# A change to a kernel

A Trainium2 kernel in Tile for eight cores. Each change is traced through the code before it is run; then its result is given, and at the end why.

## The reference

~~~python
import jax, jax.numpy as jnp
from jax import lax
import numpy as np
D_MODEL = 1024
BATCH = 1
SEQ = 1024
DEPTH = 1
MIX_WIDTH = D_MODEL
HGRN_WIDTH = MIX_WIDTH // 2
CONV_WIDTH = MIX_WIDTH - HGRN_WIDTH
HGRN_HEAD_DIM = 128
HGRN_HEADS = HGRN_WIDTH // HGRN_HEAD_DIM
CONV_GROUPS = 4
CONV_GROUP_DIM = CONV_WIDTH // CONV_GROUPS
CONV_TAPS = 3
CHUNK = 64
IN_COLS = 4 * HGRN_WIDTH + 3 * CONV_WIDTH
PEER_HEADS = 8
PEER_NKEYS = 128
PEER_EXPERTS = PEER_NKEYS * PEER_NKEYS
PEER_QDIM = 256
PEER_HALF = PEER_QDIM // 2
PEER_TOPK = 16
TOKEN_BLOCK = 128
EPS = 1e-6
kernel_name = "hymba_hgrn2_shortconv_peer_adaln"
def rmsnorm(x, w):
    xf = x.astype(jnp.float32)
    y = xf * lax.rsqrt(jnp.mean(xf * xf, axis=-1, keepdims=True) + EPS)
    return (y * w.astype(jnp.float32)).astype(x.dtype)
def group_rmsnorm(x, w, groups):
    shp = x.shape
    xg = x.reshape(shp[:-1] + (groups, shp[-1] // groups))
    return rmsnorm(xg, w.reshape(groups, shp[-1] // groups)).reshape(shp)
def hgrn2_chunkwise(q, k, v, log_f):
    B, H, S, DK = q.shape
    DV = v.shape[-1]
    n = S // CHUNK
    def to_chunks(t):
        return t.reshape(B, H, n, CHUNK, t.shape[-1]).transpose(2, 0, 1, 3, 4)
    qc, kc, vc, gc = to_chunks(q), to_chunks(k), to_chunks(v), to_chunks(log_f)
    causal = jnp.tril(jnp.ones((CHUNK, CHUNK), dtype=bool))[:, :, None]
    def step(state, inp):
        qb, kb, vb, gb = inp
        b = jnp.cumsum(gb, axis=2)
        diff = b[:, :, :, None, :] - b[:, :, None, :, :]
        decay = jnp.exp(jnp.where(causal, diff, -jnp.inf))
        scores = jnp.einsum('bhtd,bhsd,bhtsd->bhts', qb, kb, decay)
        o = (jnp.einsum('bhts,bhsv->bhtv', scores, vb)
             + jnp.einsum('bhtd,bhdv->bhtv', qb * jnp.exp(b), state))
        b_last = b[:, :, -1:, :]
        new_state = (jnp.exp(b_last[:, :, 0, :])[..., None] * state
                     + jnp.einsum('bhsd,bhsv->bhdv', kb * jnp.exp(b_last - b), vb))
        return new_state, o
    s0 = jnp.zeros((B, H, DK, DV), jnp.float32)
    _, o = lax.scan(step, s0, (qc, kc, vc, gc))
    return o.transpose(1, 2, 0, 3, 4).reshape(B, H, S, DV)
def hgrn2_group(p, lb, onorm_w):
    B, S, _ = p.shape
    pf = p.astype(jnp.float32)
    q, f_raw, i, g = jnp.split(pf, 4, axis=-1)
    f = lb + (1.0 - lb) * jax.nn.sigmoid(f_raw)
    log_f = jnp.log(f)
    k = (1.0 - lb) * jax.nn.sigmoid(-f_raw)
    def heads(t):
        return t.reshape(B, S, HGRN_HEADS, HGRN_HEAD_DIM).transpose(0, 2, 1, 3)
    o = hgrn2_chunkwise(heads(q), heads(k), heads(i), heads(log_f))
    o = o.transpose(0, 2, 1, 3).reshape(B, S, HGRN_WIDTH)
    o = group_rmsnorm(o, onorm_w, HGRN_HEADS) * jax.nn.silu(g)
    return o.astype(p.dtype)
def short_conv_group(p, conv_w, onorm_w):
    b_gate, c_gate, xin = jnp.split(p, 3, axis=-1)
    u = c_gate * xin
    y = lax.conv_general_dilated(
        u, conv_w[:, None, :].astype(u.dtype), window_strides=(1,),
        padding=[(CONV_TAPS - 1, 0)], dimension_numbers=('NWC', 'WIO', 'NWC'),
        feature_group_count=CONV_WIDTH)
    y = b_gate * y
    return group_rmsnorm(y, onorm_w, CONV_GROUPS)
def peer(h, w_query, sub_keys, expert_u, expert_v):
    B, S, D = h.shape
    hb = h.reshape(B * S // TOKEN_BLOCK, TOKEN_BLOCK, D)
    def block(xb):
        T = xb.shape[0]
        q = (xb @ w_query).reshape(T, PEER_HEADS, 2, PEER_HALF)
        s = jnp.einsum('thpk,hpnk->thpn', q, sub_keys).astype(jnp.float32)
        top_s, top_i = lax.top_k(s, PEER_TOPK)
        cand_s = top_s[:, :, 0, :, None] + top_s[:, :, 1, None, :]
        cand_i = top_i[:, :, 0, :, None] * PEER_NKEYS + top_i[:, :, 1, None, :]
        best_s, best_pos = lax.top_k(cand_s.reshape(T, PEER_HEADS, PEER_TOPK * PEER_TOPK), PEER_TOPK)
        idx = jnp.take_along_axis(cand_i.reshape(T, PEER_HEADS, PEER_TOPK * PEER_TOPK), best_pos, axis=-1)
        gate = jax.nn.softmax(best_s, axis=-1)
        u = expert_u[idx]
        v = expert_v[idx]
        act = jax.nn.gelu(jnp.einsum('td,thkd->thk', xb, u).astype(jnp.float32), approximate=False)
        return jnp.einsum('thk,thkd->td', (gate * act).astype(xb.dtype), v)
    return lax.map(block, hb).reshape(B, S, D)
def setup_float32(seed: int = 0) -> dict:
    key = jax.random.key(0)
    ks = jax.random.split(key, 17)
    f32 = jnp.float32
    D = D_MODEL
    return {
        "x": jax.random.normal(ks[0], (BATCH, SEQ, D), f32),
        "c": jax.random.normal(ks[1], (BATCH, D), f32),
        "w_ada": jax.random.normal(ks[2], (DEPTH, D, 6 * D), f32) * (0.5 * D ** -0.5),
        "b_ada": jax.random.normal(ks[3], (DEPTH, 6 * D), f32) * 0.02,
        "norm1_w": 1.0 + 0.02 * jax.random.normal(ks[4], (DEPTH, D), f32),
        "w_in": jax.random.normal(ks[5], (DEPTH, D, IN_COLS), f32) * D ** -0.5,
        "hgrn_lb_logits": jax.random.normal(ks[6], (DEPTH + 1, HGRN_WIDTH), f32) * 0.5,
        "hgrn_onorm_w": 1.0 + 0.02 * jax.random.normal(ks[7], (DEPTH, HGRN_WIDTH), f32),
        "conv_w": jax.random.normal(ks[8], (DEPTH, CONV_TAPS, CONV_WIDTH), f32) * CONV_TAPS ** -0.5,
        "conv_onorm_w": 1.0 + 0.02 * jax.random.normal(ks[9], (DEPTH, CONV_WIDTH), f32),
        "w_out": jax.random.normal(ks[10], (DEPTH, MIX_WIDTH, D), f32) * MIX_WIDTH ** -0.5,
        "norm2_w": 1.0 + 0.02 * jax.random.normal(ks[11], (DEPTH, D), f32),
        "peer_w_query": jax.random.normal(ks[12], (DEPTH, D, PEER_HEADS * PEER_QDIM), f32) * D ** -0.5,
        "peer_sub_keys": jax.random.normal(ks[13], (DEPTH, PEER_HEADS, 2, PEER_NKEYS, PEER_HALF), f32) * PEER_HALF ** -0.5,
        "peer_u": jax.random.normal(ks[14], (DEPTH, PEER_EXPERTS, D), f32) * D ** -0.5,
        "peer_v": jax.random.normal(ks[15], (DEPTH, PEER_EXPERTS, D), f32),
        "final_norm_w": 1.0 + 0.02 * jax.random.normal(ks[16], (D,), f32),
    }
def reference_float32(x, c, w_ada, b_ada, norm1_w, w_in, hgrn_lb_logits, hgrn_onorm_w, conv_w,
              conv_onorm_w, w_out, norm2_w, peer_w_query, peer_sub_keys, peer_u, peer_v,
              final_norm_w):
    lower_bounds = jnp.cumsum(jax.nn.softmax(hgrn_lb_logits.astype(jnp.float32), axis=0), axis=0)
    c_act = jax.nn.silu(c)
    for l in range(DEPTH):
        mod = (c_act @ w_ada[l] + b_ada[l])[:, None, :]
        shift1, scale1, gate1, shift2, scale2, gate2 = jnp.split(mod, 6, axis=-1)
        h = rmsnorm(x, norm1_w[l]) * (1.0 + scale1) + shift1
        proj = h @ w_in[l]
        y_a = hgrn2_group(proj[..., :4 * HGRN_WIDTH], lower_bounds[l], hgrn_onorm_w[l])
        y_b = short_conv_group(proj[..., 4 * HGRN_WIDTH:], conv_w[l], conv_onorm_w[l])
        mix = jnp.concatenate([y_a, y_b], axis=-1) @ w_out[l]
        x = x + gate1 * mix
        h = rmsnorm(x, norm2_w[l]) * (1.0 + scale2) + shift2
        x = x + gate2 * peer(h, peer_w_query[l], peer_sub_keys[l], peer_u[l], peer_v[l])
    return rmsnorm(x, final_norm_w)
_drawn_inputs = setup_float32
def setup_float32(seed=0):
    import zlib
    import numpy as np
    out = dict(_drawn_inputs(seed))
    spreads = {}
    factors = {'norm1_w': 3.2,
     'hgrn_onorm_w': 51.003,
     'conv_onorm_w': 117.301,
     'final_norm_w': 26.598,
     'norm2_w': 22.288}
    for name, (base, spread) in spreads.items():
        noise = np.random.default_rng([zlib.crc32(name.encode()), seed]).standard_normal(out[name].shape)
        drawn = base * np.exp(spread * noise) if base else spread * noise
        out[name] = __import__('jax').numpy.asarray(drawn.astype(out[name].dtype))
    for name, factor in factors.items():
        out[name] = (out[name] * factor).astype(out[name].dtype)
    return out
def setup_inputs():
    return {k: jnp.asarray(v).astype(jnp.bfloat16) for k, v in setup_float32(0).items()}
def reference(**inputs):
    out = reference_float32(**{k: v.astype(jnp.float32) for k, v in inputs.items()})
    return jax.tree.map(lambda v: v.astype(jnp.bfloat16), out)
~~~

## The kernel

This version passes the check below. Parts that the changes do not touch are left out, as marked.

~~~python
from contextlib import ExitStack
from concourse import mybir, bass
BF = mybir.dt.bfloat16
F32 = mybir.dt.float32
I32 = mybir.dt.int32
U16 = mybir.dt.uint16
ALU = mybir.AluOpType
ACT = mybir.ActivationFunctionType
AX = mybir.AxisListType
RG = [list(range(8))]
EPS = 1e-6
def input_shard_spec():
    ab = ("core_a", "core_b")
    abh = ("core_a", "core_b", "hbm")
    return {
        "hgrn_lb_logits": (None, ab),
        "hgrn_onorm_w": (None, ab),
        "conv_w": (None, None, ab),
        "conv_onorm_w": (None, ab),
        "peer_w_query": (None, None, abh),
        "peer_sub_keys": (None, abh, None, None, None),
        "peer_u": (None, abh, None),
        "peer_v": (None, abh, None),
    }
def after(tc, later, earlier, sync=False):
    cls = mybir.DependencyClass.Sync if sync else mybir.DependencyClass.NoSync
    tc.add_manual_dep(later.ins, earlier.ins.name, mybir.DependencyInfo(cls, mybir.DependencyReason.DATA), reason="order")
def exchange(tc, out, in_, pattern, rearrange=False):
    with tc.collective(replica_groups=RG, shared_outs=[out], sems=1) as cc:
        (sem,) = cc.sems
        kw = {"rearrange": pattern} if rearrange else {"repeat": pattern}
        inc = cc.remote_dma_broadcast_einops(out, in_, remote_sem=sem, **kw)
        cc.wait_inc(sem, inc, acquire=[out])
AG = "R p f -> S p R f"
A2A = "R p S f -> S p R f"
def kernel(tc, ins, outs):
    nc = tc.nc
    V, S, G, T = nc.vector, nc.scalar, nc.gpsimd, nc.tensor
    pid = nc.partition_id()
    head = pid // 2
    half = pid % 2
    slot = pid * half
    def act(out, in_, f, **kw):
        return S.activation(out, in_, f, **kw)
    P = tc.sbuf_pool(name="persist", bufs=1)
    PS = tc.psum_pool(name="ps", bufs=1)
    with P as per, PS as psp, ExitStack() as regions:
        EN = mybir.EngineType
        regions.enter_context(tc.manual_schedule(engines={EN.PE, EN.DVE, EN.Activation}))
        def bank(dt=F32, shape=(128, 512), tag="A", bufs=5):
            return psp.tile(list(shape), dt, name="bk" + tag, tag=tag, bufs=bufs)
        def tbank(shape, dt):
            return psp.tile(list(shape), dt, name="tb", tag="T", bufs=3)
        identf = per.tile([128, 128], F32, name="identf")
        ident = per.tile([128, 128], BF, name="ident")
        ones = per.tile([128, 128], BF, name="ones")
        onesf = per.tile([128, 128], F32, name="onesf")
        iota0 = per.tile([128, 128], BF, name="iota0")
        iota1 = per.tile([128, 128], BF, name="iota1")
        iotai = per.tile([128, 4, 128], I32, name="iotai")
# ... lines 61 to 63 left out
        G.affine_select(out=identf[:], in_=onesf[:], pattern=[[-1, 128]], compare_op=ALU.is_equal,
                        fill=0.0, base=0, channel_multiplier=1)
        G.affine_select(out=ident[:], in_=ones[:], pattern=[[-1, 128]], compare_op=ALU.is_equal,
                        fill=0.0, base=0, channel_multiplier=1)
# ... lines 68 to 70 left out
        epst = per.tile([128, 2], F32, name="epst")
        V.memset(epst[:, 0:1], 1024 * EPS)
        V.memset(epst[:, 1:2], 128 * EPS)
        def rsqrt(out, in_, col):
            act(out, in_, ACT.Ln, bias=epst[:, col:col + 1])
            act(out, out, ACT.Exp, scale=-0.5)
        UT = [per.tile([128, 8, 128], BF, name=f"UT{e}", tag=f"uv{e}") for e in range(16)]
        wq = per.tile([128, 8, 256], BF, name="wq")
        keysT = per.tile([128, 2, 128], BF, name="keysT")
        vT1 = per.tile([128, 10], F32, name="vT1")
        vT = per.tile([128, 33], F32, name="vT")
        modA = per.tile([128, 8, 2], F32, name="modA")
        modB = per.tile([128, 8, 4], F32, name="modB")
        a2 = per.tile([128, 8], F32, name="a2")
        g2bc = per.tile([128, 1024], F32, name="g2bc")
        fwg = per.tile([128, 256], F32, name="fwg")
        blk = per.tile([128, 128], F32, name="blk")
        x1T = per.tile([128, 8, 128], F32, name="x1T")
        h2T = per.tile([128, 2, 8, 64], BF, name="h2T")
        with tc.sbuf_pool(name="front", bufs=1) as fr:
            vec1 = fr.tile([10, 128], BF, name="vec1")
            vecs = fr.tile([33, 128], BF, name="vecs")
            wadaA = fr.tile([128, 8, 256], BF, name="wadaA")
            wadaB = fr.tile([128, 8, 512], BF, name="wadaB", tag="wb")
            xh = fr.tile([128, 4, 1024], BF, name="xh", tag="xh")
            win = fr.tile([128, 8, 7, 128], BF, name="win")
            xo = fr.tile([128, 1024], BF, name="xo")
            keys = fr.tile([128, 2, 128], BF, name="keys")
            wout = fr.tile([128, 8, 1024], BF, name="wout")
            r128 = lambda ap: ap.rearrange("o (r c) -> (o r) c", c=128)
            wa = ins["w_ada"][0].rearrange("(k p) n -> p k n", p=128)
            S.dma_start(out=vec1[0:8, :], in_=r128(ins["c"][:, :]))
            S.dma_start(out=vec1[8:10, :], in_=r128(ins["b_ada"][:, bass.ds(pid * 256, 256)]))
            for q in range(2):
                nc.sync.dma_start(out=wadaA[:, 4 * q:4 * q + 4, :], in_=wa[:, 4 * q:4 * q + 4, bass.ds(pid * 256, 256)])
            for t in range(4):
                nc.sync.dma_start(out=xh[:, t, :], in_=ins["x"][0, bass.ds(half * 512 + t * 128, 128), :])
            vecB = fr.tile([4, 128], BF, name="vecB")
            for lo_, n_, src in ((0, 8, r128(ins["norm1_w"][:, :])), (8, 8, r128(ins["norm2_w"][:, :])),
                                 (16, 2, ins["hgrn_lb_logits"][:, :]), (18, 1, ins["hgrn_onorm_w"][:, :]),
                                 (19, 3, ins["conv_w"][0]), (22, 1, ins["conv_onorm_w"][:, :]),
                                 (23, 8, ins["final_norm_w"][:].rearrange("(r c) -> r c", c=128))):
                nc.sync.dma_start(out=vecs[lo_:lo_ + n_, :], in_=src)
            nc.sync.dma_start(out=vecB[:], in_=r128(ins["b_ada"][:, bass.ds(2048 + pid * 512, 512)]))
            queue = []
            def paced(out, in_, depth):
                d = nc.sync.dma_start(out=out, in_=in_)
                if len(queue) >= depth:
                    after(tc, d, queue[-depth], sync=True)
                queue.append(d)
                return d
            def late_loads(gate):
                for b in (1, 2, 0, 5, 6, 4, 3):
                    src = ins["w_in"][0, :, bass.ds(head * 128 + 512 * b, 128)]
                    d = nc.sync.dma_start(out=win[:, :, b, :], in_=src.rearrange("(k p) c -> p k c", p=128))
                    after(tc, d, gate, sync=True)
                    queue.append(d)
                for q in range(4):
                    paced(wadaB[:, 2 * q:2 * q + 2, :], wa[:, 2 * q:2 * q + 2, bass.ds(2048 + pid * 512, 512)], 4)
                wo = ins["w_out"][0].rearrange("(k p) d -> p k d", p=128)
                for q in range(8):
                    paced(wout[:, q, :], wo[:, q, :], 4)
            def last_loads(gate):
                for s in range(2):
                    d = paced(xo[64 * s:64 * s + 64, :], ins["x"][0, bass.ds(pid * 64 + 512 * s, 64), :], 3)
                    after(tc, d, gate, sync=True)
                ustage = []
                for e in range(16):
                    u = fr.tile([128, 1024], BF, name="ust", tag="ust", bufs=5)
                    paced(u[:], ins["peer_u"][0, e * 128:(e + 1) * 128, :], 3)
                    ustage.append(u)
                    if e == 7:
                        paced(wq[:], ins["peer_w_query"][0].rearrange("(k p) n -> p k n", p=128), 3)
                        paced(keys[:], ins["peer_sub_keys"][0, 0].rearrange("z n k -> n z k"), 3)
                return ustage
            tv1 = tbank([128, 10], BF)
            T.transpose(tv1[:], vec1[:], ident[0:10, 0:10])
            V.tensor_copy(vT1[:], tv1[:])
            cact = fr.tile([128, 8], BF, name="cact")
            ce = fr.tile([128, 8], F32, name="ce")
# ... lines 151 to 154 left out
            def modulation(w, cols, bias, out):
                mp = bank(shape=(128, cols), tag="T", bufs=3)
                for n in range(cols):
                    for k in range(8):
                        T.matmul(mp[:, n:n + 1], lhsT=w[:, k, n * 128:(n + 1) * 128], rhs=cact[:, k:k + 1],
                                 start=(k == 0), stop=(k == 7))
                mine = fr.tile([128, cols], F32, name=f"mine{cols}")
                gate = V.tensor_add(mine[:], mp[:], bias)
                exchange(tc, out, mine[:], AG)
                return gate
            ss = fr.tile([128, 4], F32, name="ss")
            rs = fr.tile([128, 4], F32, name="rs")
            junk = fr.tile([128, 1024], BF, name="junk")
            junk2 = fr.tile([128, 1024], BF, name="junk2")
            hi = fr.tile([128, 4, 128], BF, name="hi")
            lo = fr.tile([128, 4, 128], BF, name="lo")
            dg = fr.tile([128, 4, 128], F32, name="dg")
            def sumsq(t):
                if t % 2 == 0:
                    act(junk[:], xh[:, t, :], ACT.Square, accum_out=ss[:, t:t + 1])
                else:
                    V.scalar_tensor_tensor(junk2[:], xh[:, t, :], 1.0, xh[:, t, :], op0=ALU.mult, op1=ALU.mult, accum_out=ss[:, t:t + 1])
            def scales(t):
                rsqrt(rs[:, t:t + 1], ss[:, t:t + 1], 0)
                V.tensor_scalar(dg[:, t, :], identf[:], rs[:, t:t + 1], 32.0, op0=ALU.mult, op1=ALU.mult)
                V.tensor_copy(hi[:, t, :], dg[:, t, :])
                V.tensor_sub(lo[:, t, :], dg[:, t, :], hi[:, t, :])
# ... lines 182 to 193 left out
            tv = tbank([128, 31], BF)
            T.transpose(tv[:], vecs[0:31, :], ident[0:31, 0:31])
            V.tensor_copy(vT[:, 0:31], tv[:])
            a1 = fr.tile([128, 8], F32, name="a1")
            V.scalar_tensor_tensor(a1[:], modfA[:, 8:16], 1.0, vT[:, 0:8], op0=ALU.add, op1=ALU.mult)
            hT = fr.tile([128, 8, 512], BF, name="hT")
            for d in range(8):
                pt = bank()
                for t in range(4):
                    o = pt[:, t * 128:(t + 1) * 128]
                    w = xh[:, t, d * 128:(d + 1) * 128]
                    T.matmul(o, lhsT=w, rhs=hi[:, t, :], start=True, stop=False)
                    T.matmul(o, lhsT=w, rhs=lo[:, t, :], start=False, stop=True)
                if d % 2:
                    V.tensor_scalar(hT[:, d, :], pt[:], a1[:, d:d + 1], modfA[:, d:d + 1], op0=ALU.mult, op1=ALU.add)
                else:
                    act(hT[:, d, :], pt[:], ACT.Identity, scale=a1[:, d:d + 1], bias=modfA[:, d:d + 1])
            regions.close()
            regions.enter_context(tc.manual_schedule(engines={EN.PE}))
            lbd = fr.tile([128, 2], F32, name="lbd")
            V.tensor_sub(lbd[:, 0:1], vT[:, 17:18], vT[:, 16:17])
            V.tensor_sub(lbd[:, 1:2], vT[:, 16:17], vT[:, 17:18])
            act(lbd[:, 0:2], lbd[:, 0:2], ACT.Exp)
            V.tensor_scalar(lbd[:, 0:2], lbd[:, 0:2], 1.0, None, op0=ALU.add)
            V.reciprocal(lbd[:, 0:2], lbd[:, 0:2])
            lb, oml = lbd[:, 0:1], lbd[:, 1:2]
            won = fr.tile([128, 2], F32, name="won")
            r128f = float(128.0 ** 0.5)
            V.tensor_scalar(won[:, 0:1], vT[:, 18:19], r128f, None, op0=ALU.mult)
            V.tensor_scalar(won[:, 1:2], vT[:, 22:23], r128f, None, op0=ALU.mult)
            scanm = fr.tile([128, 8, 64], F32, name="scanm")
            V.memset(scanm[:], 1.0)
            V.memset(scanm[:, :, 0:1], 0.0)
            cmask = fr.tile([128, 64], F32, name="cmask")
            for z in range(2):
                G.affine_select(out=cmask[64 * z:64 * z + 64, :], in_=onesf[64 * z:64 * z + 64, 0:64], pattern=[[1, 64]],
                                compare_op=ALU.is_ge, fill=0.0, base=0, channel_multiplier=-1)
            def project(b):
                p = bank()
                for k in range(8):
                    T.matmul(p[:], lhsT=win[:, k, b, :], rhs=hT[:, k, :], start=(k == 0), stop=(k == 7))
                return p
            f512 = lambda name, dt=F32: fr.tile([128, 512], dt, name=name, tag="x", bufs=13) if dt == F32 else fr.tile([128, 512], dt, name=name)
# ... lines 237 to 251 left out
            dec = fr.tile([128, 8], F32, name="dec")
            act(dec[:], blf, ACT.Exp)
            pv = bank()
            for t in range(4):
# ... lines 256 to 258 left out
            vt = fr.tile([128, 4, 128], BF, name="vt")
# ... lines 260 to 266 left out
            bcum = fr.tile([128, 9], F32, name="bcum")
# ... lines 268 to 281 left out
            def flip(src, name):
                dst = fr.tile([128, 4, 128], BF, name=name)
                tk = tbank([128, 4, 128], BF)
                for t in range(4):
                    T.transpose(tk[:, t, :], src[:, t * 128:(t + 1) * 128], ident[:])
                V.tensor_copy(dst[:], tk[:])
                return dst
            kdT = flip(kdb, "kdT")
            kvp = [bank() for _ in range(2)]
            for c in range(8):
                z, t = c % 2, c // 2
                T.matmul(kvp[z][:, t * 128:(t + 1) * 128], lhsT=kdT[64 * z:64 * z + 64, t, :], rhs=vt[64 * z:64 * z + 64, t, :],
                         start=True, stop=True)
            keT = flip(keb, "keT")
            pse = bank(shape=(128, 128), tag="T", bufs=3)
            for t in range(4):
                T.matmul(pse[:], lhsT=keT[:, t, :], rhs=vt[:, t, :], start=(t == 0), stop=(t == 3))
            send = fr.tile([128, 128], BF, name="send")
            sent = S.copy(send[:], pse[:])
            sg9 = fr.tile([128, 9, 128], BF, name="sg9")
            V.memset(sg9[:, 0, :], 0.0)
            exchange(tc, sg9[:, 1:9, :], send[:], AG)
            ustage = last_loads(sent)
            px = project(6)
            up = fr.tile([128, 514], F32, name="up")
            V.tensor_mul(up[:, 2:514], px[:], csb[:])
            utail = fr.tile([128, 2], F32, name="utail")
            V.tensor_copy(utail[:], up[:, 512:514])
            ug = fr.tile([128, 9, 2], F32, name="ug")
            V.memset(ug[:, 0, :], 0.0)
            exchange(tc, ug[:, 1:9, :], utail[:], AG)
            st = fr.tile([128, 7, 128], F32, name="st")
            stb = fr.tile([128, 7, 128], BF, name="stb")
            V.tensor_copy(st[:, 0, :], kvp[0][:, 0:128])
            for c in range(1, 7):
                z, t = c % 2, c // 2
                V.scalar_tensor_tensor(st[:, c, :], st[:, c - 1, :], dec[:, c:c + 1], kvp[z][:, t * 128:(t + 1) * 128],
                                       op0=ALU.mult, op1=ALU.add)
            S.copy(stb[:], st[:])
            sin = fr.tile([128, 128], BF, name="sin")
            S.copy(sin[:], sg9[:, bass.ds(slot, 1), :].rearrange("p a b -> p (a b)"))
            e1 = f512("e1")
            G.tensor_tensor(e1[:].rearrange("p (c i s) -> p c i s", c=8, i=4), b4, bmid.to_broadcast([128, 8, 4, 16]), op=ALU.subtract)
            act(e1[:], e1[:], ACT.Exp)
            qt = f512("qt", BF)
            V.tensor_mul(qt[:], e1[:], qs[:])
            eb = f512("eb")
            act(eb[:], bb[:], ACT.Exp)
            qd = f512("qd", BF)
            V.tensor_mul(qd[:], eb[:], qs[:])
            act(bx[:], bx[:], ACT.Exp)
            qx = f512("qx", BF)
            V.tensor_mul(qx[:], bx[:], qs[:])
            kt = fr.tile([128, 4, 8, 64], BF, name="kt", tag="kt")
            G.memset(kt[:], 0.0)
            k3 = kk[:].rearrange("p (c s) -> p c s", c=8)
            for i in range(4):
                n = 16 * (i + 1)
                kdf = f512("kdf")[:].rearrange("p (c s) -> p c s", c=8)
                G.tensor_tensor(kdf[:, :, 0:n], bmid[:, :, i, :].to_broadcast([128, 8, n]), b3[:, :, 0:n], op=ALU.subtract)
                act(kdf[:, :, 0:n], kdf[:, :, 0:n], ACT.Exp)
                V.tensor_mul(kt[:, i, :, 0:n], kdf[:, :, 0:n], k3[:, :, 0:n])
            def flips():
                for e in range(16):
                    for q in range(2):
                        tp = tbank([128, 4, 128], BF)
                        for j in range(4):
                            T.transpose(tp[:, j, :], ustage[e][:, (4 * q + j) * 128:(4 * q + j + 1) * 128], ident[:])
                        dst = UT[e][:, 4 * q:4 * q + 4, :]
                        if q:
                            V.tensor_copy(dst, tp[:])
                        else:
                            S.copy(dst, tp[:])
                        yield
            table = flips()
            def flip_table(n):
                for _ in range(n):
                    next(table, None)
# ... lines 360 to 365 left out
            vTB = fr.tile([128, 4], F32, name="vTB")
            V.tensor_copy(vTB[:], tvB[:])
            modulation(wadaB, 4, vTB[:], modB[:])
            dgs = fr.tile([128, 2, 8, 128], F32, name="dgs", tag="wb")
            dgg, dgw = dgs[:, 0], dgs[:, 1]
            identb = identf[:].unsqueeze(1).to_broadcast([128, 8, 128])
            selc = fr.tile([128, 4, 32, 4], F32, name="selc")
            V.tensor_copy(up[:, 0:2], ug[:, bass.ds(slot, 1), :].rearrange("p a b -> p (a b)"))
            yc = f512("yc")
            act(yc[:], up[:, 0:512], ACT.Copy, scale=vT[:, 19:20])
            V.scalar_tensor_tensor(yc[:], up[:, 1:513], vT[:, 20:21], yc[:], op0=ALU.mult, op1=ALU.add)
            V.scalar_tensor_tensor(yc[:], up[:, 2:514], vT[:, 21:22], yc[:], op0=ALU.mult, op1=ALU.add)
            V.tensor_mul(yc[:], yc[:], bsb[:])
            sq = f512("sq", BF)
            act(sq[:], yc[:], ACT.Square)
            psc = bank()
# ... lines 382 to 386 left out
            sc = fr.tile([128, 4, 128], BF, name="sc")
# ... lines 388 to 396 left out
            yT1 = fr.tile([128, 8, 64], BF, name="yT1")
            V.scalar_tensor_tensor(yT1[:].rearrange("p a b -> p (a b)"), yc[:], won[:, 1:2], rc[:], op0=ALU.mult, op1=ALU.mult)
            yr1 = fr.tile([128, 8, 64], BF, name="yr1")
# ... lines 400 to 404 left out
            for c in range(1, 8):
                T.matmul(po[:, c * 64:(c + 1) * 64], lhsT=stb[:, c - 1, :], rhs=qd[:, c * 64:(c + 1) * 64], start=False, stop=False)
            T.matmul(po[:], lhsT=sin[:], rhs=qx[:], start=False, stop=True)
            gs = f512("gs")
            ge = f512("ge")
            V.tensor_scalar(ge[:], pg[:], -40.0, None, op0=ALU.max)
            act(ge[:], ge[:], ACT.Exp, scale=-1.0)
# ... lines 412 to 422 left out
            yT0 = fr.tile([128, 8, 64], BF, name="yT0")
            V.tensor_mul(yT0[:].rearrange("p a b -> p (a b)"), os_[:], ro[:])
            yr0 = fr.tile([128, 8, 64], BF, name="yr0")
            exchange(tc, yr0[:], yT0[:], A2A, rearrange=True)
            V.scalar_tensor_tensor(a2[:], modfB[:, 16:24], 1.0, vT[:, 8:16], op0=ALU.add, op1=ALU.mult)
            V.tensor_scalar(a2[:], a2[:], 32.0, None, op0=ALU.mult)
            xoT = fr.tile([128, 8, 128], BF, name="xoT")
            for q in range(2):
# ... lines 431 to 434 left out
            sq2 = fr.tile([128, 8, 128], BF, name="sq2")
            zx = fr.tile([128, 2, 8, 128], F32, name="zx", tag="xh")
            x1a = zx[:, 0]
            pm = [bank() for _ in range(2)]
            def mix(yr, kb, first):
                for d in range(8):
                    for h in range(4):
                        T.matmul(pm[d // 4][:, d % 4 * 128:d % 4 * 128 + 128], lhsT=wout[:, kb + h, d * 128:(d + 1) * 128],
                                 rhs=yr[:, 2 * h:2 * h + 2, :], start=(first and d % 4 == 0 and h == 0),
                                 stop=(not first and d % 4 == 3 and h == 3))
# ... lines 445 to 452 left out
            pss = psp.tile([128, 128], F32, name="pss", tag="A", bufs=5)
# ... lines 454 to 459 left out
            r2 = fr.tile([128, 128], F32, name="r2")
# ... lines 461 to 468 left out
            for j in range(2):
                T.transpose(tpk[:, j, :], keys[:, j, :], ident[:])
            S.copy(keysT[:], tpk[:])
            G.tensor_tensor(dgg, identb, modfB[:, 24:32].unsqueeze(2).to_broadcast([128, 8, 128]), op=ALU.mult)
            G.tensor_tensor(dgw, identb, vT[:, 23:31].unsqueeze(2).to_broadcast([128, 8, 128]), op=ALU.mult)
            G.memset(selc[:], 0.0)
# ... lines 475 to 489 left out
            x1r = fr.tile([128, 1024], F32, name="x1r", tag="kt")
            scr = nc.dram_tensor("x1scr", [128, 1024], F32)
            for q in range(2):
                px1 = bank()
                for j in range(4):
                    T.transpose(px1[:, j * 128:(j + 1) * 128], x1T[:, 4 * q + j, :], identf[:])
                S.copy(x1r[:, q * 512:(q + 1) * 512], px1[:])
            nc.sync.dma_start(out=scr[:, :], in_=x1r[:])
        with tc.sbuf_pool(name="late", bufs=1, reuse_waits="tile") as lt:
            hAt = lt.tile([128, 2, 8, 512], BF, name="hAt")
# ... lines 500 to 503 left out
            W = lt.tile([128, 16, 8, 8, 16], BF, name="W")
            Wv = lambda i, s: W[:, i, 4 * s:4 * s + 4].rearrange("p q r t -> p r q t")
            Gr = [lt.tile([128, 8, 16, 64], BF, name=f"Gr{s}") for s in range(2)]
            def gemm1():
                for s in range(2):
                    for i in range(16):
                        pa = bank()
                        for k in range(8):
                            T.matmul(pa[:], lhsT=UT[i][:, k, :], rhs=hrhs(s, k), start=(k == 0), stop=(k == 7))
                        yield act(Wv(i, s), pa[:].rearrange("p (r q t) -> p r q t", r=8, q=4), ACT.Gelu)
            units = gemm1()
            def run(n):
                m = None
                for _ in range(n):
                    m = next(units, None) or m
                return m
            def gated(s):
                for q in range(4):
                    w = W[:, :, 4 * s + q].rearrange("p i r t -> p r i t")
                    V.tensor_mul(w, w, Gr[s][:, :, :, 16 * q:16 * q + 16])
            with tc.sbuf_pool(name="route", bufs=1, reuse_waits="tile") as rt:
                qT = rt.tile([128, 2, 8, 2, 64], BF, name="qT", tag="ohj", bufs=2)
                sp = rt.tile([128, 16, 128], F32, name="sp")
# ... lines 527 to 540 left out
                tv16 = rt.tile([128, 16, 16], F32, name="tv16")
# ... lines 542 to 545 left out
                ki = rt.tile([128, 16, 16], I32, name="ki")
                kf = rt.tile([128, 8, 2, 16], F32, name="kf")
# ... lines 548 to 552 left out
                C = rt.tile([128, 8, 50], F32, name="C")
                E = rt.tile([128, 8, 50], F32, name="E")
# ... lines 555 to 563 left out
                C2 = rt.tile([128, 8, 50], F32, name="C2", tag="c2")
                tt = rt.tile([128, 8, 16], F32, name="tt")
# ... lines 566 to 569 left out
                mask = rt.tile([128, 8, 50], F32, name="mask")
                V.tensor_tensor(mask[:], C[:], tt[:, :, 15:16].to_broadcast([128, 8, 50]), op=ALU.is_ge)
                pe = rt.tile([128, 8, 50], F32, name="pe", tag="c2")
# ... lines 573 to 575 left out
                z = rt.tile([128, 8, 1], F32, name="z")
                V.tensor_reduce(z[:], pe[:], axis=AX.X, op=ALU.add)
                V.reciprocal(z[:], z[:])
                key = rt.tile([128, 8, 50], F32, name="key")
# ... lines 580 to 583 left out
                sk = rt.tile([128, 8, 16], F32, name="sk")
# ... lines 585 to 588 left out
                skr = rt.tile([128, 8, 16], F32, name="skr")
                exchange(tc, skr[:], sk[:], A2A, rearrange=True)
                pair = rt.tile([128, 3, 128], BF, name="pair")
                hi16 = skr[:].bitcast(I32).rearrange("p h a -> p (h a)")
                pi = rt.tile([128, 2, 128], I32, name="pi")
# ... lines 594 to 597 left out
                pT = rt.tile([128, 3, 128, 2], BF, name="pT")
# ... lines 599 to 603 left out
                Gs = [rt.tile([128, 8, 16, 64], BF, name=f"Gs{s}", tag="g", bufs=2) for s in range(2)]
                two = lambda ap: ap.rearrange("p t (a z) -> p t a z", z=2)
                io = [t[:].rearrange("p (a z) -> p a z", z=2).unsqueeze(1).to_broadcast([128, 16, 64, 2]) for t in (iota1, iota0)]
                for s in range(2):
                    for b in range(4):
                        tb = slice(s * 64 + b * 16, s * 64 + b * 16 + 16)
                        idx = [pT[:, n, tb, :].unsqueeze(2).to_broadcast([128, 16, 64, 2]) for n in range(3)]
                        ohi = rt.tile([128, 16, 128], BF, name="ohi", tag="ohi", bufs=2)
                        ohj = rt.tile([128, 16, 128], BF, name="ohj", tag="ohj", bufs=2)
# ... lines 613 to 632 left out
            Vt = [per.tile([128, 1024], BF, name=f"V{i}", tag=f"uv{i}") for i in range(16)]
            for i in range(16):
                nc.sync.dma_start(out=Vt[i][:], in_=ins["peer_v"][0, i * 128:(i + 1) * 128, :])
            with tc.sbuf_pool(name="outp", bufs=1, reuse_waits="tile") as ot:
                x1g = ot.tile([128, 4, 256], F32, name="x1g")
                x1h = ot.tile([128, 2, 4, 256], BF, name="x1h")
# ... lines 639 to 643 left out
                def gather_sum(g, sl):
                    pr = bank(shape=(128, 256), tag="T", bufs=3)
                    for z in range(2):
                        T.matmul(pr[sl], lhsT=ident[sl, sl], rhs=x1h[sl, z, g, :], start=(z == 0), stop=False)
                    for r in range(8):
                        T.matmul(pr[sl], lhsT=ident[sl, sl], rhs=rcv[g][sl, r, :], start=False, stop=(r == 7))
                    tmp = ot.tile([128, 256], F32, name="tmp", tag="tmp", bufs=2)
                    ssq = ot.tile([128, 2], F32, name="ssq", tag="ssq", bufs=2)
                    act(tmp[sl], pr[sl], ACT.Square, accum_out=ssq[sl, 0:1])
                    state["s"] = (g, sl, pr, ssq)
                def norm_out():
                    g, sl, pr, ssq = state.pop("s")
                    pss2 = psp.tile([128, 1], F32, name="pss2", tag="T", bufs=3)
                    T.matmul(pss2[sl], lhsT=blk[sl, sl], rhs=ssq[sl, 0:1], start=True, stop=True)
                    act(ssq[sl, 1:2], pss2[sl], ACT.Ln, bias=epst[sl, 0:1])
                    act(ssq[sl, 1:2], ssq[sl, 1:2], ACT.Exp, scale=-0.5)
                    fo = ot.tile([128, 256], BF, name="fo", tag="fo", bufs=2)
                    V.scalar_tensor_tensor(fo[sl], pr[sl], ssq[sl, 1:2], fwg[sl], op0=ALU.mult, op1=ALU.mult)
                    fa = ot.tile([128, 8, 256], BF, name="fa", tag="fa", bufs=2)
                    exchange(tc, fa[sl], fo[sl], AG)
                    nc.sync.dma_start(out=ov[g // 2, g % 2, sl], in_=fa[sl])
                full, low, high = slice(0, 128), slice(0, 64), slice(64, 128)
                pending = {2: (0, full), 4: (1, full), 6: (2, full), 7: (3, low)}
                for q in range(8):
                    g, n = q // 2, q % 2
                    if n == 0:
                        rc_ = ot.tile([128, 8, 256], BF, name="rcv", tag="rcv", bufs=2)
                        rcv.append(rc_)
                    snd = ot.tile([128, 1024], BF, name="snd", tag="snd", bufs=3)
# ... lines 673 to 692 left out
~~~

## The check

Each version is built for the chip and then run in the instruction-level simulator with its race detector on. The run must end, and the outputs must be finite and agree with the reference within bounds. A version can fail by a data race, a semaphore race, a deadlock, NaN or inf, wrong values, a read of memory that it has not written, or a refusal by the build. The simulator fills memory that was never written with NaN and refuses most reads of bytes that still belong to an earlier tile. Tile gives a tile its slot at its first write; tiles of one tag take their slots in the order in which the code first writes them, while other ready work may be reordered; a deadlock over slots is found when the kernel is built.

## Change 1, to the kernel above

~~~diff
--- before.py
+++ after.py
@@ -46,7 +46,7 @@
     PS = tc.psum_pool(name="ps", bufs=1)
     with P as per, PS as psp, ExitStack() as regions:
         EN = mybir.EngineType
-        regions.enter_context(tc.manual_schedule(engines={EN.PE, EN.DVE, EN.Activation}))
+        regions.enter_context(tc.manual_schedule(engines={EN.PE, EN.DVE, EN.Activation, EN.Pool}))
         def bank(dt=F32, shape=(128, 512), tag="A", bufs=5):
             return psp.tile(list(shape), dt, name="bk" + tag, tag=tag, bufs=bufs)
         def tbank(shape, dt):
@@ -77,8 +77,8 @@
         UT = [per.tile([128, 8, 128], BF, name=f"UT{e}", tag=f"uv{e}") for e in range(16)]
         wq = per.tile([128, 8, 256], BF, name="wq")
         keysT = per.tile([128, 2, 128], BF, name="keysT")
-        vT1 = per.tile([128, 10], F32, name="vT1")
-        vT = per.tile([128, 33], F32, name="vT")
+        vT1 = per.tile([128, 20], F32, name="vT1")
+        vT = per.tile([128, 21], F32, name="vT")
         modA = per.tile([128, 8, 2], F32, name="modA")
         modB = per.tile([128, 8, 4], F32, name="modB")
         a2 = per.tile([128, 8], F32, name="a2")
@@ -88,8 +88,8 @@
         x1T = per.tile([128, 8, 128], F32, name="x1T")
         h2T = per.tile([128, 2, 8, 64], BF, name="h2T")
         with tc.sbuf_pool(name="front", bufs=1) as fr:
-            vec1 = fr.tile([10, 128], BF, name="vec1")
-            vecs = fr.tile([33, 128], BF, name="vecs")
+            vec1 = fr.tile([20, 128], BF, name="vec1")
+            vecs = fr.tile([21, 128], BF, name="vecs")
             wadaA = fr.tile([128, 8, 256], BF, name="wadaA")
             wadaB = fr.tile([128, 8, 512], BF, name="wadaB", tag="wb")
             xh = fr.tile([128, 4, 1024], BF, name="xh", tag="xh")
@@ -101,17 +101,16 @@
             wa = ins["w_ada"][0].rearrange("(k p) n -> p k n", p=128)
             S.dma_start(out=vec1[0:8, :], in_=r128(ins["c"][:, :]))
             S.dma_start(out=vec1[8:10, :], in_=r128(ins["b_ada"][:, bass.ds(pid * 256, 256)]))
+            S.dma_start(out=vec1[10:18, :], in_=r128(ins["norm1_w"][:, :]))
+            S.dma_start(out=vec1[18:20, :], in_=ins["hgrn_lb_logits"][:, :])
             for q in range(2):
                 nc.sync.dma_start(out=wadaA[:, 4 * q:4 * q + 4, :], in_=wa[:, 4 * q:4 * q + 4, bass.ds(pid * 256, 256)])
             for t in range(4):
                 nc.sync.dma_start(out=xh[:, t, :], in_=ins["x"][0, bass.ds(half * 512 + t * 128, 128), :])
             vecB = fr.tile([4, 128], BF, name="vecB")
-            for lo_, n_, src in ((0, 8, r128(ins["norm1_w"][:, :])), (8, 8, r128(ins["norm2_w"][:, :])),
-                                 (16, 2, ins["hgrn_lb_logits"][:, :]), (18, 1, ins["hgrn_onorm_w"][:, :]),
-                                 (19, 3, ins["conv_w"][0]), (22, 1, ins["conv_onorm_w"][:, :]),
-                                 (23, 8, ins["final_norm_w"][:].rearrange("(r c) -> r c", c=128))):
-                nc.sync.dma_start(out=vecs[lo_:lo_ + n_, :], in_=src)
-            nc.sync.dma_start(out=vecB[:], in_=r128(ins["b_ada"][:, bass.ds(2048 + pid * 512, 512)]))
+            small = ((0, 8, r128(ins["norm2_w"][:, :])), (8, 1, ins["hgrn_onorm_w"][:, :]),
+                     (9, 3, ins["conv_w"][0]), (12, 1, ins["conv_onorm_w"][:, :]),
+                     (13, 8, ins["final_norm_w"][:].rearrange("(r c) -> r c", c=128)))
             queue = []
             def paced(out, in_, depth):
                 d = nc.sync.dma_start(out=out, in_=in_)
@@ -125,6 +124,10 @@
                     d = nc.sync.dma_start(out=win[:, :, b, :], in_=src.rearrange("(k p) c -> p k c", p=128))
                     after(tc, d, gate, sync=True)
                     queue.append(d)
+                    if b == 0:
+                        for lo_, n_, v_ in small:
+                            nc.sync.dma_start(out=vecs[lo_:lo_ + n_, :], in_=v_)
+                        nc.sync.dma_start(out=vecB[:], in_=r128(ins["b_ada"][:, bass.ds(2048 + pid * 512, 512)]))
                 for q in range(4):
                     paced(wadaB[:, 2 * q:2 * q + 2, :], wa[:, 2 * q:2 * q + 2, bass.ds(2048 + pid * 512, 512)], 4)
                 wo = ins["w_out"][0].rearrange("(k p) d -> p k d", p=128)
@@ -143,8 +146,8 @@
                         paced(wq[:], ins["peer_w_query"][0].rearrange("(k p) n -> p k n", p=128), 3)
                         paced(keys[:], ins["peer_sub_keys"][0, 0].rearrange("z n k -> n z k"), 3)
                 return ustage
-            tv1 = tbank([128, 10], BF)
-            T.transpose(tv1[:], vec1[:], ident[0:10, 0:10])
+            tv1 = tbank([128, 20], BF)
+            T.transpose(tv1[:], vec1[:], ident[0:20, 0:20])
             V.tensor_copy(vT1[:], tv1[:])
             cact = fr.tile([128, 8], BF, name="cact")
             ce = fr.tile([128, 8], F32, name="ce")
@@ -191,36 +194,30 @@
             sumsq(3)
             scales(2)
             scales(3)
-            tv = tbank([128, 31], BF)
-            T.transpose(tv[:], vecs[0:31, :], ident[0:31, 0:31])
-            V.tensor_copy(vT[:, 0:31], tv[:])
             a1 = fr.tile([128, 8], F32, name="a1")
-            V.scalar_tensor_tensor(a1[:], modfA[:, 8:16], 1.0, vT[:, 0:8], op0=ALU.add, op1=ALU.mult)
+            V.scalar_tensor_tensor(a1[:], modfA[:, 8:16], 1.0, vT1[:, 10:18], op0=ALU.add, op1=ALU.mult)
             hT = fr.tile([128, 8, 512], BF, name="hT")
-            for d in range(8):
-                pt = bank()
-                for t in range(4):
-                    o = pt[:, t * 128:(t + 1) * 128]
+            pts = [bank() if d < 5 else bank(tag="T", bufs=3) for d in range(8)]
+            for t in range(4):
+                for d in range(8):
+                    o = pts[d][:, t * 128:(t + 1) * 128]
                     w = xh[:, t, d * 128:(d + 1) * 128]
                     T.matmul(o, lhsT=w, rhs=hi[:, t, :], start=True, stop=False)
                     T.matmul(o, lhsT=w, rhs=lo[:, t, :], start=False, stop=True)
+            for d in range(8):
                 if d % 2:
-                    V.tensor_scalar(hT[:, d, :], pt[:], a1[:, d:d + 1], modfA[:, d:d + 1], op0=ALU.mult, op1=ALU.add)
+                    V.tensor_scalar(hT[:, d, :], pts[d][:], a1[:, d:d + 1], modfA[:, d:d + 1], op0=ALU.mult, op1=ALU.add)
                 else:
-                    act(hT[:, d, :], pt[:], ACT.Identity, scale=a1[:, d:d + 1], bias=modfA[:, d:d + 1])
+                    act(hT[:, d, :], pts[d][:], ACT.Identity, scale=a1[:, d:d + 1], bias=modfA[:, d:d + 1])
             regions.close()
-            regions.enter_context(tc.manual_schedule(engines={EN.PE}))
+            regions.enter_context(tc.manual_schedule(engines={EN.PE, EN.Pool}))
             lbd = fr.tile([128, 2], F32, name="lbd")
-            V.tensor_sub(lbd[:, 0:1], vT[:, 17:18], vT[:, 16:17])
-            V.tensor_sub(lbd[:, 1:2], vT[:, 16:17], vT[:, 17:18])
+            V.tensor_sub(lbd[:, 0:1], vT1[:, 19:20], vT1[:, 18:19])
+            V.tensor_sub(lbd[:, 1:2], vT1[:, 18:19], vT1[:, 19:20])
             act(lbd[:, 0:2], lbd[:, 0:2], ACT.Exp)
             V.tensor_scalar(lbd[:, 0:2], lbd[:, 0:2], 1.0, None, op0=ALU.add)
             V.reciprocal(lbd[:, 0:2], lbd[:, 0:2])
             lb, oml = lbd[:, 0:1], lbd[:, 1:2]
-            won = fr.tile([128, 2], F32, name="won")
-            r128f = float(128.0 ** 0.5)
-            V.tensor_scalar(won[:, 0:1], vT[:, 18:19], r128f, None, op0=ALU.mult)
-            V.tensor_scalar(won[:, 1:2], vT[:, 22:23], r128f, None, op0=ALU.mult)
             scanm = fr.tile([128, 8, 64], F32, name="scanm")
             V.memset(scanm[:], 1.0)
             V.memset(scanm[:, :, 0:1], 0.0)
@@ -251,6 +248,29 @@
             blf = blast.rearrange("p c o -> p (c o)")
             dec = fr.tile([128, 8], F32, name="dec")
             act(dec[:], blf, ACT.Exp)
+            def qside():
+                e1 = f512("e1")
+                G.tensor_tensor(e1[:].rearrange("p (c i s) -> p c i s", c=8, i=4), b4, bmid.to_broadcast([128, 8, 4, 16]), op=ALU.subtract)
+                act(e1[:], e1[:], ACT.Exp)
+                qt = f512("qt", BF)
+                V.tensor_mul(qt[:], e1[:], qs[:])
+                eb = f512("eb")
+                act(eb[:], bb[:], ACT.Exp)
+                qd = f512("qd", BF)
+                V.tensor_mul(qd[:], eb[:], qs[:])
+                act(bx[:], bx[:], ACT.Exp)
+                qx = f512("qx", BF)
+                V.tensor_mul(qx[:], bx[:], qs[:])
+                kt = fr.tile([128, 4, 8, 64], BF, name="kt", tag="kt")
+                G.memset(kt[:], 0.0)
+                k3 = kk[:].rearrange("p (c s) -> p c s", c=8)
+                for i in range(4):
+                    n = 16 * (i + 1)
+                    kdf = f512("kdf")[:].rearrange("p (c s) -> p c s", c=8)
+                    G.tensor_tensor(kdf[:, :, 0:n], bmid[:, :, i, :].to_broadcast([128, 8, n]), b3[:, :, 0:n], op=ALU.subtract)
+                    act(kdf[:, :, 0:n], kdf[:, :, 0:n], ACT.Exp)
+                    V.tensor_mul(kt[:, i, :, 0:n], kdf[:, :, 0:n], k3[:, :, 0:n])
+                return qt, qd, qx, kt
             pv = bank()
             for t in range(4):
                 for k in range(8):
@@ -286,30 +306,34 @@
                     T.transpose(tk[:, t, :], src[:, t * 128:(t + 1) * 128], ident[:])
                 V.tensor_copy(dst[:], tk[:])
                 return dst
+            tv = tbank([128, 21], BF)
+            T.transpose(tv[:], vecs[:], ident[0:21, 0:21])
+            V.tensor_copy(vT[:], tv[:])
+            won = fr.tile([128, 2], F32, name="won")
+            r128f = float(128.0 ** 0.5)
+            V.tensor_scalar(won[:, 0:1], vT[:, 8:9], r128f, None, op0=ALU.mult)
+            V.tensor_scalar(won[:, 1:2], vT[:, 12:13], r128f, None, op0=ALU.mult)
             kdT = flip(kdb, "kdT")
             kvp = [bank() for _ in range(2)]
             for c in range(8):
                 z, t = c % 2, c // 2
                 T.matmul(kvp[z][:, t * 128:(t + 1) * 128], lhsT=kdT[64 * z:64 * z + 64, t, :], rhs=vt[64 * z:64 * z + 64, t, :],
                          start=True, stop=True)
+            px = project(6)
+            up = fr.tile([128, 514], F32, name="up")
+            V.tensor_mul(up[:, 2:514], px[:], csb[:])
             keT = flip(keb, "keT")
             pse = bank(shape=(128, 128), tag="T", bufs=3)
             for t in range(4):
                 T.matmul(pse[:], lhsT=keT[:, t, :], rhs=vt[:, t, :], start=(t == 0), stop=(t == 3))
-            send = fr.tile([128, 128], BF, name="send")
-            sent = S.copy(send[:], pse[:])
-            sg9 = fr.tile([128, 9, 128], BF, name="sg9")
-            V.memset(sg9[:, 0, :], 0.0)
+            send = fr.tile([128, 132], BF, name="send")
+            sent = S.copy(send[:, 0:128], pse[:])
+            V.tensor_copy(send[:, 128:132].bitcast(F32), up[:, 512:514])
+            sg9 = fr.tile([128, 9, 132], BF, name="sg9")
+            G.memset(sg9[:, 0, :], 0.0)
+            qt, qd, qx, kt = qside()
             exchange(tc, sg9[:, 1:9, :], send[:], AG)
             ustage = last_loads(sent)
-            px = project(6)
-            up = fr.tile([128, 514], F32, name="up")
-            V.tensor_mul(up[:, 2:514], px[:], csb[:])
-            utail = fr.tile([128, 2], F32, name="utail")
-            V.tensor_copy(utail[:], up[:, 512:514])
-            ug = fr.tile([128, 9, 2], F32, name="ug")
-            V.memset(ug[:, 0, :], 0.0)
-            exchange(tc, ug[:, 1:9, :], utail[:], AG)
             st = fr.tile([128, 7, 128], F32, name="st")
             stb = fr.tile([128, 7, 128], BF, name="stb")
             V.tensor_copy(st[:, 0, :], kvp[0][:, 0:128])
@@ -318,29 +342,8 @@
                 V.scalar_tensor_tensor(st[:, c, :], st[:, c - 1, :], dec[:, c:c + 1], kvp[z][:, t * 128:(t + 1) * 128],
                                        op0=ALU.mult, op1=ALU.add)
             S.copy(stb[:], st[:])
-            sin = fr.tile([128, 128], BF, name="sin")
+            sin = fr.tile([128, 132], BF, name="sin")
             S.copy(sin[:], sg9[:, bass.ds(slot, 1), :].rearrange("p a b -> p (a b)"))
-            e1 = f512("e1")
-            G.tensor_tensor(e1[:].rearrange("p (c i s) -> p c i s", c=8, i=4), b4, bmid.to_broadcast([128, 8, 4, 16]), op=ALU.subtract)
-            act(e1[:], e1[:], ACT.Exp)
-            qt = f512("qt", BF)
-            V.tensor_mul(qt[:], e1[:], qs[:])
-            eb = f512("eb")
-            act(eb[:], bb[:], ACT.Exp)
-            qd = f512("qd", BF)
-            V.tensor_mul(qd[:], eb[:], qs[:])
-            act(bx[:], bx[:], ACT.Exp)
-            qx = f512("qx", BF)
-            V.tensor_mul(qx[:], bx[:], qs[:])
-            kt = fr.tile([128, 4, 8, 64], BF, name="kt", tag="kt")
-            G.memset(kt[:], 0.0)
-            k3 = kk[:].rearrange("p (c s) -> p c s", c=8)
-            for i in range(4):
-                n = 16 * (i + 1)
-                kdf = f512("kdf")[:].rearrange("p (c s) -> p c s", c=8)
-                G.tensor_tensor(kdf[:, :, 0:n], bmid[:, :, i, :].to_broadcast([128, 8, n]), b3[:, :, 0:n], op=ALU.subtract)
-                act(kdf[:, :, 0:n], kdf[:, :, 0:n], ACT.Exp)
-                V.tensor_mul(kt[:, i, :, 0:n], kdf[:, :, 0:n], k3[:, :, 0:n])
             def flips():
                 for e in range(16):
                     for q in range(2):
@@ -370,11 +373,11 @@
             dgg, dgw = dgs[:, 0], dgs[:, 1]
             identb = identf[:].unsqueeze(1).to_broadcast([128, 8, 128])
             selc = fr.tile([128, 4, 32, 4], F32, name="selc")
-            V.tensor_copy(up[:, 0:2], ug[:, bass.ds(slot, 1), :].rearrange("p a b -> p (a b)"))
+            V.tensor_copy(up[:, 0:2], sin[:, 128:132].bitcast(F32))
             yc = f512("yc")
-            act(yc[:], up[:, 0:512], ACT.Copy, scale=vT[:, 19:20])
-            V.scalar_tensor_tensor(yc[:], up[:, 1:513], vT[:, 20:21], yc[:], op0=ALU.mult, op1=ALU.add)
-            V.scalar_tensor_tensor(yc[:], up[:, 2:514], vT[:, 21:22], yc[:], op0=ALU.mult, op1=ALU.add)
+            act(yc[:], up[:, 0:512], ACT.Copy, scale=vT[:, 9:10])
+            V.scalar_tensor_tensor(yc[:], up[:, 1:513], vT[:, 10:11], yc[:], op0=ALU.mult, op1=ALU.add)
+            V.scalar_tensor_tensor(yc[:], up[:, 2:514], vT[:, 11:12], yc[:], op0=ALU.mult, op1=ALU.add)
             V.tensor_mul(yc[:], yc[:], bsb[:])
             sq = f512("sq", BF)
             act(sq[:], yc[:], ACT.Square)
@@ -404,7 +407,7 @@
                 T.matmul(po[:, t * 128:(t + 1) * 128], lhsT=vt[:, t, :], rhs=sc[:, t, :], start=(t == 0), stop=False)
             for c in range(1, 8):
                 T.matmul(po[:, c * 64:(c + 1) * 64], lhsT=stb[:, c - 1, :], rhs=qd[:, c * 64:(c + 1) * 64], start=False, stop=False)
-            T.matmul(po[:], lhsT=sin[:], rhs=qx[:], start=False, stop=True)
+            T.matmul(po[:], lhsT=sin[:, 0:128], rhs=qx[:], start=False, stop=True)
             gs = f512("gs")
             ge = f512("ge")
             V.tensor_scalar(ge[:], pg[:], -40.0, None, op0=ALU.max)
@@ -424,7 +427,7 @@
             V.tensor_mul(yT0[:].rearrange("p a b -> p (a b)"), os_[:], ro[:])
             yr0 = fr.tile([128, 8, 64], BF, name="yr0")
             exchange(tc, yr0[:], yT0[:], A2A, rearrange=True)
-            V.scalar_tensor_tensor(a2[:], modfB[:, 16:24], 1.0, vT[:, 8:16], op0=ALU.add, op1=ALU.mult)
+            V.scalar_tensor_tensor(a2[:], modfB[:, 16:24], 1.0, vT[:, 0:8], op0=ALU.add, op1=ALU.mult)
             V.tensor_scalar(a2[:], a2[:], 32.0, None, op0=ALU.mult)
             xoT = fr.tile([128, 8, 128], BF, name="xoT")
             for q in range(2):
@@ -470,7 +473,7 @@
                 T.transpose(tpk[:, j, :], keys[:, j, :], ident[:])
             S.copy(keysT[:], tpk[:])
             G.tensor_tensor(dgg, identb, modfB[:, 24:32].unsqueeze(2).to_broadcast([128, 8, 128]), op=ALU.mult)
-            G.tensor_tensor(dgw, identb, vT[:, 23:31].unsqueeze(2).to_broadcast([128, 8, 128]), op=ALU.mult)
+            G.tensor_tensor(dgw, identb, vT[:, 13:21].unsqueeze(2).to_broadcast([128, 8, 128]), op=ALU.mult)
             G.memset(selc[:], 0.0)
             for c in range(4):
                 G.memset(selc[:, c, :, c:c + 1], 32.0)
@@ -495,6 +498,8 @@
                     T.transpose(px1[:, j * 128:(j + 1) * 128], x1T[:, 4 * q + j, :], identf[:])
                 S.copy(x1r[:, q * 512:(q + 1) * 512], px1[:])
             nc.sync.dma_start(out=scr[:, :], in_=x1r[:])
+        regions.close()
+        regions.enter_context(tc.manual_schedule(engines={EN.PE}))
         with tc.sbuf_pool(name="late", bufs=1, reuse_waits="tile") as lt:
             hAt = lt.tile([128, 2, 8, 512], BF, name="hAt")
             hA = [hAt[:, s] for s in range(2)]
~~~

### Trace

1. The hunks, in order.
 - The first `manual_schedule` gains `EN.Pool`, so Pool order becomes code order.
 - `vT1` grows to 20 columns and `vT` shrinks to 21; `vec1` becomes [20,128] and `vecs` [21,128].
 - Two ACT-queue loads fill `vec1` rows 10..19. The `vecs`/`vecB` loads move into `late_loads`, after the load with b == 0.
 - `tv1` becomes [128,20].
 - The early `tv` block goes; `a1` reads `vT1[:, 10:18]`. The hT loop takes eight banks at once, five of tag A and three of tag T.
 - The second region is {PE, Pool}; `lbd` reads `vT1` 18..19; `won` moves.
 - `qside()` is defined early and called before the state exchange. `tv`/`won` land before `kdT`.
 - `px = project(6)` and `up` move before `keT`; `send` and `sg9` widen to 132 BF columns carrying the conv tail; the `ug` exchange goes.
 - `sin` is 132 wide; `up[:, 0:2]` is read from it; `vT` indices are renumbered.
 - After the front pool the region closes and reopens as {PE}.

2. Row layout. `vec1`: 0..7 c, 8..9 b_ada, 10..17 norm1, 18..19 lb logits. The logits shard on core_a and core_b leaves 128 columns, so two rows of 128 fit. The transpose has in [20,128], identity [20,20] and out [128,20] BF in a BF bank. 20 is even, so the paired 2-byte writes that the Trainium skill's PSUM page describes stay aligned. `lbd` used 17 minus 16 and now uses 19 minus 18: same meaning. Column 0 is still b1-b0, so lb = 1/(1+exp(b1-b0)). Closed.

3. `vecs`: norm2 0..7, onorm 8, conv_w 9..11, conv_onorm 12, final 13..20, 21 rows in all. Uses: `won` 8 and 12, taps 9, 10, 11, `a2` 0:8, `dgw` 13:21. All match the old indices 18, 22, 19..21, 8:16 and 23:31. The transpose is 21 wide, an odd count. The cited warning: a last slot without a partner is paired with zero, zeroing the half-word after the last element. Column 21 of `tv` is outside the tile and nobody reads it; `V.tensor_copy(vT[:], tv[:])` reads 0..20. The old count 31 was odd also, and the bank is private to this tile. Closed.

4. Who writes `vecs` before `T.transpose(tv[:], vecs[:]...)`? The loads are issued in `late_loads(gate)`, whose call is in omitted lines. The function body needs `win` for `project`, so it is called before `project` runs, and `tv` follows later projects. The b order is 1, 2, 0, 5, 6, 4, 3, so b == 0 occurs once. The loop variable is `v_`; `src` is not clobbered. `small` is a plain tuple and is reused in no other place. `vecB` is read at `tvB`, later still. Does the sync queue block? The `win` loads wait for the gate, and the gate comes from an early compute instruction that does not need `vecs`. Does a printed reader of `vT` precede its new write? `a1` and `lbd` now use `vT1`; the first printed readers are `won`, after the copy. Omitted lines 237 to 281 could read `vT`, but the diff context shows no sign of it. Closed on printed lines.

5. Eight banks. Tags A(5)+T(3) = 8 banks. `pts` makes five A and three T tiles. First writes come in the t = 0 pass, d = 0..7. T slots were held earlier by `tv1` and the `modulation` result `mp`, plus omitted uses. `mp` is released by `gate = V.tensor_add(mine[:], mp[:], bias)`, and `tv1` by its copy. Could a PE wait form a cycle? PE needs a slot freed by DVE instructions that come earlier in code order; those need earlier PE work only. DVE and ACT in code order then reach the hT evictions after the matmuls. `a1` waits on `modfA`, from an exchange, which does not need the PE matmuls. No cycle.

6. Within a bank, groups (t, lo) use start=True at each t. The next group's start clears bits of the bank, but each group's two matmuls are adjacent: hi start, lo accumulate, then another bank. For bank d, t = 1 start comes after t = 0 finished; data is kept and only bits clear. Correct. `bank(tag="T", bufs=3)` is [128,512] F32 = 2 KiB, one bank. Reads follow all four groups. Closed.

7. Next A use: `project` takes A slots freed by evictions d = 0..4; T by d = 5..7. Those evictions precede in code. Closed.

8. Bank holdings around the moved `px`. Live A tiles: `kvp` two, held until the `st` chain; `px` one, released by the `V.tensor_mul` into `up`; `pv`, evicted into `vt`; perhaps `pg`, held until `ge` later. `csb` must exist before the multiply into `up` that follows `project(6)`, so the projection behind it has been evicted in omitted lines; since nothing printed between the new place of `px` and its old one touches `csb`, it exists. Counting them all gives kvp 2 + pg 1 + px 1 (+ a bsb projection) = at most 5; the old code too had `kvp` live at `px`, as `kvp` was released only by `st` after it. Moving across `keT`/`pse`, which are tag T, adds nothing to A. `tv` in T is freed by its copy. Closed.

9. The f512 F32 ring: tag "x" with 13 buffers. `qside` allocates `e1`, `eb` and four `kdf`, six tiles, in the same relative order as before, and no f512 call of tag x stands between the old and new place in printed lines (`up`, `st` are separately named). The definition stands early, but calls happen after the omitted `kdb`, `keb` allocations. So slot order is unchanged. `kdf` i = 0..3 may wait on released tiles; which of them depends on readers earlier in code. With Pool in manual order, Pool runs `cmask` selects, omitted Pool work, `G.memset(sg9)`, then `e1`, `kt`, the `kdf` ones. Could `kdf`'s slot depend on a reader after it in code? The previous order had the same tiles, first written in the same order. Its readers: `bb`, `qs`, `kk`, `bx` are read inside `qside`; a tile read only by something between the new call and the old place (`st`, `sin`, exchanges) would not be tag x, as those read `kvp`, `dec`, `sg9`, `px`, `csb`. `csb` may be tag x; its reader is now before the call. Closed.

10. Closure names. `qside` uses `b4, bmid, qs, bb, bx, kk, b3, blf`. The body runs at the call, after omitted lines 260..281, where `bx` would be made, next to `bcum`. The names were bound at the old place, and nothing printed between binds them. Locals of `kernel` resolve at call. But `kt`, `e1` become local to `qside`; `qt, qd, qx, kt` return. `e1`, `eb`, `kdf` are not used outside in printed lines. `kt` tag "kt" is reused by `x1r`, afterwards. `k3` is local now; no printed use elsewhere.

11. Pool and the collective. Does a manual Pool order deadlock with `exchange`? Collective or remote DMA instructions may be issued by Pool. The exchange of `send` follows `qside` in Pool order: Pool waits for `bmid`, `kk`, slots: all local. Across cores every core runs the same order, so no cycle of cross-core waits. Later exchanges stand in code order: modB, yT1, yT0, each waited with `cc.wait_inc(sem, inc, acquire=[out])`. If the wait sits on Pool, then after the `send` exchange Pool blocks until peers send; peers send without needing anything later. For modB's Pool wait: peers' `wadaB` loads are on sync. `last_loads(sent)` loads are on sync, with `ust` bufs=5 slots freed by `flips` on PE; sync order is not manual. No cycle visible.

12. Tail bits. `V.tensor_copy(send[:, 128:132].bitcast(F32), up[:, 512:514])`: four BF = two F32; byte offset 256, 4-aligned; tile row 264 bytes. `up[:, 512:514]` was written by the multiply to 2:514. Row count: `send` AG into `sg9[:, 1:9, :]`, [128,8,132] from [128,132], pattern "R p f -> S p R f", f = 132. The DMA does not cast. `G.memset(sg9[:, 0, :], 0.0)` writes row 0, giving +0.0 F32 in the tail.

13. The risk: `S.copy(sin[:], sg9[...])` passes F32 halves as bf16 through ScalarE. The page says ScalarE computes in FP32 internally. An F32's low half seen as bf16 can be any 16-bit pattern: a NaN if its exponent bits are all ones, about 1 in 256 values. Are there low bits at all? `up` is F32 from a PSUM product, so its low halves are arbitrary. With 128 partitions x 2 values x 8 cores, some 2048 halves, about 8 read as bf16 NaN or inf. Conversion bf16→fp32→bf16 is exact for normals; a NaN payload may be quietened, setting a mantissa bit, and a subnormal flushed would only alter low mantissa bits of the F32. Either change sits in the low 16 bits: relative effect under 2^-7. The high half is a proper bf16 of finite magnitude, copied exactly. So values stay finite and near. Would the simulator object to NaN "on the way"? The check faults NaN or inf in an output or on the way. The copy reads NaN-looking bf16 and writes NaN-looking bf16 to `sin`. If the simulator flags non-finite operands of an instruction, this trips on data. Only cores with slot nonzero (pid odd: 1, 3, 5, 7) read such a row, row pid, i.e. core pid-1's data: four cores x 256 low halves = 1024, expected 4 hits. The chance of none is about e^-4.

14. The matmul takes `sin[:, 0:128]`, so the tail never enters PE. `up[:, 0:2]` reads `sin[:, 128:132].bitcast(F32)`, 4-aligned at byte 256 of `sin`. Finite.

15. Removed waits: `ug`'s exchange went with its reader. The last region reopened as {PE} after the front pool restores Pool freedom for `late`. `Vt`, `gated` and output code are untouched.

16. Ranking: everything structural closes. The riskiest access is `S.copy(sin[:], sg9[...])`, where F32 low halves pass as bf16 and some 4 of 1024 are expected to have all-ones exponents. A finiteness check on instruction operands or results would meet them as NaN or inf, with near certainty on this data; without such a check the values arrive within 2^-7 of the tail and pass. Since the check names NaN or inf on the way, the forecast is E, with a pass the close alternative.

Verdict before the run: it produces NaN or inf (chance of passing: 38 in 100).

### Result

The version produced NaN or inf.

~~~text
concourse.bass_interp.WorkerFailure: Worker process crashed during simulation: 3 (exit code 1)
Worker 3 raised bass_rust.NonfiniteError: send_508 has 1 nan elements, 0.005918560606060606%
~~~

## Trying a fix

Step 13 names the fault: low halves of F32 values typed as bf16. The message meets it before `sin`, in worker 3's own `send` ([128, 132]): 1 of 16,896 elements is 0.0059186 percent. The tail must travel as finite bf16 values; splitting at the sender also cures `sg9` and `sin`.

~~~diff
--- before.py
+++ after.py
@@ -329,5 +329,6 @@
             send = fr.tile([128, 132], BF, name="send")
             sent = S.copy(send[:, 0:128], pse[:])
-            V.tensor_copy(send[:, 128:132].bitcast(F32), up[:, 512:514])
+            V.tensor_copy(send[:, 128:130], up[:, 512:514])
+            V.tensor_sub(send[:, 130:132], up[:, 512:514], send[:, 128:130])
             sg9 = fr.tile([128, 9, 132], BF, name="sg9")
             G.memset(sg9[:, 0, :], 0.0)
@@ -374,5 +375,5 @@
             identb = identf[:].unsqueeze(1).to_broadcast([128, 8, 128])
             selc = fr.tile([128, 4, 32, 4], F32, name="selc")
-            V.tensor_copy(up[:, 0:2], sin[:, 128:132].bitcast(F32))
+            V.tensor_add(up[:, 0:2], sin[:, 128:130], sin[:, 130:132])
             yc = f512("yc")
             act(yc[:], up[:, 0:512], ACT.Copy, scale=vT[:, 9:10])
~~~

Both parts of the tail are rounded from finite numbers, so `send`, `sg9` and `sin` hold only finite bf16, and row 0 still sums to zero. The two parts keep about 16 bits, far finer than the bf16 output. The pair follows the existing `hi` and `lo` form, and no tile grows. What remains is a race or wrong value later in the kernel that the early stop hid, such as one from the moved loads or the Pool order. Chance of passing: 85 in 100.

The patched version passed the check.

The run confirms that finite bf16 parts satisfy the check, and that nothing later in the patched version fails it; it was not run on a chip. The patch cures the fault for the check and keeps the single exchange, the moved loads and the Pool order. It gives up the exact F32 tail, about 16 significant bits against 24, and adds one `V.tensor_sub`. No other printed exchange packs F32 bits into a bf16 tile.

## Why change 1 failed

The rule, from the message: a tensor's elements must be finite in the dtype under which they are checked. Before the change `utail` and `ug` carried the tail as F32, so its low halves were never elements of their own. If `S.copy(sin[:], ...)` rewrote a NaN pattern, only the low 16 bits would change, under 2^-7 relative.

On a chip. Only the checker objects to this; by the code and the pages no harm to the result on a chip follows (not run).

The trace in hindsight. Step 13 decided it, with about 8 hits expected in 2048 low halves over eight cores, one per core. The access was misplaced: step 16 says "The riskiest access is `S.copy(sin[:], sg9[...])`", but the message names `send`, the source. Every core's `send` carries 256 low halves, so the odd-core count of 1024 was not needed. Step 12 quoted the faulty write and passed it without this question.

Step 11's conditional Pool wait does not sit at `cc.wait_inc` itself, which by default executes nothing. Steps 4, 8, 9 and 10 leaned on left-out lines. Step 10 also lists `blf` among the names that `qside` uses; the printed body does not read it, while `act(dec[:], blf, ACT.Exp)` outside does, so the slip is harmless. Step 11 has Pool wait for `kk`, but the Pool instructions of `qside` read only `b4`, `bmid` and `b3`; `kk` is read by `V.tensor_mul`. That slip is harmless too.

Steps 13 and 16 credit the check with naming NaN or inf "on the way"; its printed text says only "NaN or inf" and that the outputs must be finite. The result settles the doubt whether non-finite elements on the way are flagged. The patched version's pass supports the structural checks in the simulator.

To carry over. When F32 data is packed by bitcast into a bf16 tile that is then sent or copied as bf16, check whether the low halves can read as NaN or inf under that dtype. Start at the sending tile, not only at later copies.
